# Sixteen expert-row slots for the last tile's weighted sums, and a later spread of the context tile's sums

A Trainium2 kernel in raw Bass, reviewed for correctness before it was run.

## The reference

~~~python
import jax, jax.numpy as jnp
from jax import lax
import numpy as np
D_MODEL = 1024
BATCH = 1
SEQ = 128
DEPTH = 1
DEC_BATCH = 1
DEC_SEQ = 512
PAST_LEN = 256
GRID_W = 64
CONV_WIDTH = 512
CONV_K = 3
NA_HEADS = 8
NA_HEAD_DIM = 64
NA_WIDTH = NA_HEADS * NA_HEAD_DIM
WIN_H = 8
WIN_W = 16
COL_BLOCK = 16
COL_BAND = 32
PEER_HEADS = 8
PEER_KEY_DIM = 256
N_KEYS = 128
N_EXPERTS = N_KEYS * N_KEYS
PEER_TOPK = 16
PEER_BLOCK = 128
LN_EPS = 1e-5
NEG_INF = -1e30
ALPHA = (2 * DEPTH) ** 0.25
BETA = (8 * DEPTH) ** -0.25
IN_COLS = 3 * CONV_WIDTH + 3 * NA_WIDTH + 2 * D_MODEL
IN_SPLITS = (CONV_WIDTH, 2 * CONV_WIDTH, 3 * CONV_WIDTH,
             3 * CONV_WIDTH + NA_WIDTH, 3 * CONV_WIDTH + 2 * NA_WIDTH,
             3 * CONV_WIDTH + 3 * NA_WIDTH, 3 * CONV_WIDTH + 3 * NA_WIDTH + D_MODEL)
kernel_name = "hybrid_flow_shortconv_natten_peer_step"
def layer_norm(x, g, b):
    xf = x.astype(jnp.float32)
    mu = jnp.mean(xf, axis=-1, keepdims=True)
    var = jnp.mean(jnp.square(xf - mu), axis=-1, keepdims=True)
    y = (xf - mu) * lax.rsqrt(var + LN_EPS)
    return y.astype(x.dtype) * g + b
def short_conv(xc, bg, cg, conv_w):
    h = cg * xc
    n = h.shape[1]
    pad = CONV_K // 2
    hp = jnp.pad(h, ((0, 0), (pad, pad), (0, 0)))
    y = conv_w[0] * hp[:, 0:n]
    for i in range(1, CONV_K):
        y = y + conv_w[i] * hp[:, i:i + n]
    return bg * y
def context_attention(q, k, v):
    s = jnp.einsum('bqhd,bkhd->bhqk', q, k).astype(jnp.float32) * (NA_HEAD_DIM ** -0.5)
    p = jax.nn.softmax(s, axis=-1).astype(v.dtype)
    return jnp.einsum('bhqk,bkhd->bqhd', p, v)
def neighbourhood_attention(q, k, v, k_ctx, v_ctx, rpb):
    b, n, h, dh = q.shape
    rows = n // GRID_W
    kh = min(WIN_H, rows)
    n_cb = GRID_W // COL_BLOCK
    r = np.arange(rows)
    row_start = np.clip(r - kh // 2, 0, rows - kh)
    row_idx = row_start[:, None] + np.arange(kh)[None, :]
    col = np.arange(GRID_W)
    col_start = np.clip(col - WIN_W // 2, 0, GRID_W - WIN_W).reshape(n_cb, COL_BLOCK)
    qcol = col.reshape(n_cb, COL_BLOCK)
    band_start = np.clip(np.arange(n_cb) * COL_BLOCK - WIN_W // 2, 0, GRID_W - COL_BAND)
    band_idx = band_start[:, None] + np.arange(COL_BAND)[None, :]
    in_win = ((band_idx[:, None, :] >= col_start[:, :, None]) &
              (band_idx[:, None, :] < col_start[:, :, None] + WIN_W))
    dr = row_idx - r[:, None] + (WIN_H - 1)
    dc = np.clip(band_idx[:, None, :] - qcol[:, :, None], -(WIN_W - 1), WIN_W - 1) + (WIN_W - 1)
    bias = rpb.astype(jnp.float32)[:, dr[:, None, None, :, None], dc[None, :, :, None, :]]
    bias = jnp.where(jnp.asarray(in_win)[None, None, :, :, None, :], bias, NEG_INF)
    qg = q.reshape(b, rows, n_cb, COL_BLOCK, h, dh)
    kg = k.reshape(b, rows, GRID_W, h, dh)
    vg = v.reshape(b, rows, GRID_W, h, dh)
    k_band = kg[:, row_idx][:, :, :, band_idx]
    v_band = vg[:, row_idx][:, :, :, band_idx]
    scale = NA_HEAD_DIM ** -0.5
    s_win = jnp.einsum('brjqhd,brijkhd->bhrjqik', qg, k_band).astype(jnp.float32) * scale + bias[None]
    s_ctx = jnp.einsum('brjqhd,bchd->bhrjqc', qg, k_ctx).astype(jnp.float32) * scale
    n_win = kh * COL_BAND
    s = jnp.concatenate([s_win.reshape(s_win.shape[:5] + (n_win,)), s_ctx], axis=-1)
    p = jax.nn.softmax(s, axis=-1).astype(v.dtype)
    p_win = p[..., :n_win].reshape(s_win.shape)
    p_ctx = p[..., n_win:]
    o = (jnp.einsum('bhrjqik,brijkhd->brjqhd', p_win, v_band) +
         jnp.einsum('bhrjqc,bchd->brjqhd', p_ctx, v_ctx))
    return o.reshape(b, n, h, dh)
def peer(x, w_query, sub_keys, expert_u, expert_v):
    b, n, d = x.shape
    t = b * n
    xt = x.reshape(t, d)
    q = (xt @ w_query).reshape(t, PEER_HEADS, 2, PEER_KEY_DIM // 2)
    s = jnp.einsum('thpd,hpkd->thpk', q, sub_keys).astype(jnp.float32)
    s_half, i_half = lax.top_k(s, PEER_TOPK)
    cand = s_half[:, :, 0, :, None] + s_half[:, :, 1, None, :]
    cand_idx = i_half[:, :, 0, :, None] * N_KEYS + i_half[:, :, 1, None, :]
    top_s, top_pos = lax.top_k(cand.reshape(t, PEER_HEADS, PEER_TOPK * PEER_TOPK), PEER_TOPK)
    experts = jnp.take_along_axis(cand_idx.reshape(t, PEER_HEADS, PEER_TOPK * PEER_TOPK), top_pos, axis=-1)
    gates = jax.nn.softmax(top_s, axis=-1).astype(x.dtype)
    hk = PEER_HEADS * PEER_TOPK
    nb = -(-t // PEER_BLOCK)
    pad = nb * PEER_BLOCK - t
    xb = jnp.pad(xt, ((0, pad), (0, 0))).reshape(nb, PEER_BLOCK, d)
    eb = jnp.pad(experts.reshape(t, hk), ((0, pad), (0, 0))).reshape(nb, PEER_BLOCK, hk)
    gb = jnp.pad(gates.reshape(t, hk), ((0, pad), (0, 0))).reshape(nb, PEER_BLOCK, hk)
    def apply_block(args):
        xs, es, gs = args
        u = expert_u[es]
        vv = expert_v[es]
        a = jax.nn.gelu(jnp.einsum('tkd,td->tk', u, xs), approximate=False)
        return jnp.einsum('tk,tkd->td', gs * a, vv)
    y = lax.map(apply_block, (xb, eb, gb)).reshape(nb * PEER_BLOCK, d)[:t]
    return y.reshape(b, n, d)
def layer(x, cond, k_ctx, v_ctx, w_ada, b_ada, w_in, conv_w, w_conv_out, w_na_out, rpb, w_o,
          ln1_g, ln1_b, w_query, sub_keys, expert_u, expert_v, ln2_g, ln2_b):
    b, n, _ = x.shape
    mods = (jax.nn.silu(cond) @ w_ada + b_ada)[:, None, :]
    sh1, sc1, ga1, sh2, sc2, ga2 = jnp.split(mods, 6, axis=-1)
    u = x * (1 + sc1) + sh1
    xc, bg, cg, q, k, v, g_conv, g_na = jnp.split(u @ w_in, IN_SPLITS, axis=-1)
    y_conv = short_conv(xc, bg, cg, conv_w)
    q = q.reshape(b, n, NA_HEADS, NA_HEAD_DIM)
    k = k.reshape(b, n, NA_HEADS, NA_HEAD_DIM)
    v = v.reshape(b, n, NA_HEADS, NA_HEAD_DIM)
    if k_ctx is None:
        y_na = context_attention(q, k, v)
    else:
        y_na = neighbourhood_attention(q, k, v, k_ctx, v_ctx, rpb)
    y_na = y_na.reshape(b, n, NA_WIDTH)
    merged = (jax.nn.sigmoid(g_conv) * (y_conv @ w_conv_out) +
              jax.nn.sigmoid(g_na) * (y_na @ w_na_out))
    x = layer_norm(ALPHA * x + ga1 * (merged @ w_o), ln1_g, ln1_b)
    u2 = x * (1 + sc2) + sh2
    x = layer_norm(ALPHA * x + ga2 * peer(u2, w_query, sub_keys, expert_u, expert_v), ln2_g, ln2_b)
    return x, k, v
def setup_inputs(seed: int = 0) -> dict:
    key = jax.random.key(seed)
    ks = jax.random.split(key, 24)
    def nrm(k, shape, s):
        return jax.random.normal(k, shape, jnp.float32) * s
    cache_shape = (DEC_BATCH, DEPTH, PAST_LEN, NA_HEADS, NA_HEAD_DIM)
    return {
        'x_prompt': nrm(ks[0], (BATCH, SEQ, D_MODEL), 1.0),
        'x_sample': nrm(ks[1], (DEC_BATCH, DEC_SEQ, D_MODEL), 1.0),
        'cache_k': nrm(ks[2], cache_shape, 1.0),
        'cache_v': nrm(ks[3], cache_shape, 1.0),
        'c': nrm(ks[4], (DEC_BATCH, D_MODEL), 1.0),
        'c_ctx': nrm(ks[5], (D_MODEL,), 1.0),
        'w_ada': nrm(ks[6], (DEPTH, D_MODEL, 6 * D_MODEL), 0.5 * D_MODEL ** -0.5),
        'b_ada': nrm(ks[7], (DEPTH, 6 * D_MODEL), 0.02),
        'w_in': nrm(ks[8], (DEPTH, D_MODEL, IN_COLS), D_MODEL ** -0.5),
        'conv_w': nrm(ks[9], (DEPTH, CONV_K, CONV_WIDTH), CONV_K ** -0.5),
        'w_conv_out': nrm(ks[10], (DEPTH, CONV_WIDTH, D_MODEL), CONV_WIDTH ** -0.5),
        'w_na_out': nrm(ks[11], (DEPTH, NA_WIDTH, D_MODEL), NA_WIDTH ** -0.5),
        'rpb': nrm(ks[12], (DEPTH, NA_HEADS, 2 * WIN_H - 1, 2 * WIN_W - 1), 0.1),
        'w_o': nrm(ks[13], (DEPTH, D_MODEL, D_MODEL), BETA * D_MODEL ** -0.5),
        'ln1_g': 1.0 + nrm(ks[14], (DEPTH, D_MODEL), 0.02),
        'ln1_b': nrm(ks[15], (DEPTH, D_MODEL), 0.02),
        'w_query': nrm(ks[16], (DEPTH, D_MODEL, PEER_HEADS * PEER_KEY_DIM), D_MODEL ** -0.5),
        'sub_keys': nrm(ks[17], (DEPTH, PEER_HEADS, 2, N_KEYS, PEER_KEY_DIM // 2), (PEER_KEY_DIM // 2) ** -0.5),
        'expert_u': nrm(ks[18], (DEPTH, N_EXPERTS, D_MODEL), D_MODEL ** -0.5),
        'expert_v': nrm(ks[19], (DEPTH, N_EXPERTS, D_MODEL), BETA),
        'ln2_g': 1.0 + nrm(ks[20], (DEPTH, D_MODEL), 0.02),
        'ln2_b': nrm(ks[21], (DEPTH, D_MODEL), 0.02),
    }
def reference(x_prompt, x_sample, cache_k, cache_v, c, c_ctx, w_ada, b_ada, w_in, conv_w,
              w_conv_out, w_na_out, rpb, w_o, ln1_g, ln1_b, w_query, sub_keys, expert_u,
              expert_v, ln2_g, ln2_b):
    h_ctx = x_prompt
    h_lat = x_sample
    new_k, new_v = [], []
    for l in range(DEPTH):
        params = (w_ada[l], b_ada[l], w_in[l], conv_w[l], w_conv_out[l], w_na_out[l], rpb[l],
                  w_o[l], ln1_g[l], ln1_b[l], w_query[l], sub_keys[l], expert_u[l], expert_v[l],
                  ln2_g[l], ln2_b[l])
        h_ctx, k_l, v_l = layer(h_ctx, c_ctx[None, :], None, None, *params)
        new_k.append(k_l)
        new_v.append(v_l)
        h_lat, _, _ = layer(h_lat, c, cache_k[:, l], cache_v[:, l], *params)
    new_cache_k = jnp.stack(new_k, axis=1)
    new_cache_v = jnp.stack(new_v, axis=1)
    return (h_ctx, h_lat, new_cache_k, new_cache_v)
_drawn_inputs = setup_inputs
def setup_inputs(seed=0):
    import zlib
    import numpy as np
    out = dict(_drawn_inputs(seed))
    spreads = {}
    factors = {'cache_k': 7.762, 'cache_v': 6.773, 'rpb': 64.0, 'ln2_g': 8.702, 'ln2_b': 8.108}
    for name, (base, spread) in spreads.items():
        noise = np.random.default_rng([zlib.crc32(name.encode()), seed]).standard_normal(out[name].shape)
        drawn = base * np.exp(spread * noise) if base else spread * noise
        out[name] = __import__('jax').numpy.asarray(drawn.astype(out[name].dtype))
    for name, factor in factors.items():
        out[name] = (out[name] * factor).astype(out[name].dtype)
    return out
~~~

## The kernel before

This version passed the check below.

Parts that the change does not touch are left out, as marked.

~~~python
from contextlib import ExitStack
import numpy as np
import concourse.bass as bass
from concourse import mybir
ALU = mybir.AluOpType
ACT = mybir.ActivationFunctionType
AX = mybir.AxisListType.X
F32 = mybir.dt.float32
U32 = mybir.dt.uint32
P = 128
D = 1024
KD = D // P
CTX, LAT = 128, 512
NT = CTX + LAT
TILES = NT // P
SECTIONS = ((0, CTX), (CTX, LAT))
GRID_W, ROWS = 64, 8
PAST = 256
HEADS, HD = 8, 64
WIN_W, COL_BLOCK, COL_BAND = 16, 16, 32
WIDE = COL_BLOCK + COL_BAND
BLOCKS = GRID_W // COL_BLOCK
RPB_H, RPB_W = 15, 31
PEER_HEADS, TOPK, NKEYS = 8, 16, 128
HK = PEER_HEADS * TOPK
CAND = TOPK * TOPK
GROUP = 8
GROUPS = HK // GROUP
SCALE = HD ** -0.5
ALPHA = 2.0 ** 0.25
EPS = 1e-5
NEG = -1e30
LOWEST = -3.0e38
HALF = 512
MERGE = ("gconv", "gna", "branch")
WSLOTS = 3
SUMMED_LATE = (3, 4)
QUAD = P // 4
LAG = 2
BAND_START = [min(max(j * COL_BLOCK - WIN_W // 2, 0), GRID_W - COL_BAND) for j in range(BLOCKS)]
MASK_OF = [0, 1, 1, 2]
# ... lines 42 to 64 left out
PROJ = (0, 2, 1, 5, 3, 4)
PROJ_AT = tuple(range(6)) + tuple(6 + 4 * n for n in range(7))
PROJ_CTX, PROJ_ALL = 6, PROJ_AT[-1]
# ... lines 68 to 73 left out
UNITS = units()
NU = len(UNITS)
# ... lines 76 to 81 left out
def backbone(nc, x_prompt, x_sample, xT, ck_T, cache_v, c_T, w_ada, b_ada, w_in, convw_T, w_conv_out,
# ... lines 83 to 85 left out
    mods_d = nc.dram_tensor("mods_d", (2, 6 * D), F32, kind="Internal").ap()
    x1_d = nc.dram_tensor("x1_d", (NT, D), F32, kind="Internal").ap()
    u2_d = nc.dram_tensor("u2_d", (NT, D), F32, kind="Internal").ap()
    def rows(prompt, sample, e):
        return prompt[0] if e == 0 else sample[0, (e - 1) * P:e * P, :]
    with ExitStack() as ctx:
        def sem(name):
            return ctx.enter_context(nc.semaphore(name))
        arena = ctx.enter_context(nc.sbuf_tensor("arena", [P, 53184], F32))
        psum = ctx.enter_context(nc.psum_tensor("psum", [P, 8 * HALF], F32))
# ... lines 96 to 105 left out
        W = [at(4096 * i, KD, HALF) for i in range(WSLOTS)] + [at(31744, KD, HALF)]
        UR = [at(12288 + 1024 * i, D) for i in range(GROUP)]
        UT = at(20480, KD, NT)
        Aq, Bk, Cy = at(25600, 4, NT), at(28160, 4, NT), at(30720, 4, NT)
        YNA = [at(33280, 4, CTX), at(33792, 4, LAT)]
        CT = [at(33792, 4, CTX), at(35840, 4, LAT)]
        VB = at(35840, 2 * BLOCKS, HALF)
        MODS = at(35840, 6 * D)[0:2, :]
        SILP = at(12288, KD, QUAD)
        PARTS4 = [at(12544 + HALF * i, HALF) for i in range(2)]
        CK = at(39936, 4, PAST)
        CV = at(40960, 2, HALF)
        WB = at(41984, HEADS, ROWS, WIDE)
        SK = at(45056, 2 * PEER_HEADS, NKEYS)
        V = [at(17408, 1, HALF), at(33792, TILES - 1, HALF)]
        KTOK = at(17920, HALF)
        S = [[at(12288 + HALF * i, HALF) for i in range(2)], [at(8192 + HALF * i, HALF) for i in range(3)]]
        PT = [[at(13312 + HALF * i, HALF) for i in range(2)], [at(10240 + HALF * i, HALF) for i in range(2)]]
        PRM = [[at(12288 + 1024 * i, D) for i in range(5)],
               [at(35840 + 1024 * i, D) for i in range(5)]]
        XB = [at(17408, D), at(43008, D)]
        SG = [at(35328, 2, CTX), at(44032, 2, LAT)]
        MT = [at(33792, KD, CTX), at(25600, KD, LAT)]
        QT = [[at(o + 4 * P * i, 4, P) for i in range(2)] for o in (34816, 25600)]
        XR = [at(18432, D)] + [at(40960 + 1024 * (e % 2), D) for e in range(1, TILES)]
        U2 = [at(19456, D)] + [at(29696 + 1024 * (e % 2), D) for e in range(1, TILES)]
        CANDS = [at(12288 if e == 0 else 29696, PEER_HEADS, CAND) for e in range(TILES)]
        EQ = [at(14336 if e == 0 else 40960, PEER_HEADS, CAND) for e in range(TILES)]
        LATE = {e: at(35840 + 2048 * i, 4, HALF) for i, e in enumerate(SUMMED_LATE)}
        VR = [UR] + [[at(1024 * i, D) for i in range(GROUP)]] * (TILES - 1)
        U2B = [at(47104, D), at(43008, D)] + [at(20480 + 1024 * (e % 2), D) for e in range(2, TILES)]
        X1B = [at(22528 + 1024 * i, D) for i in range(2)]
        PRM2 = [at(24576, D), at(31744, D), at(32768, D)]
        YR = [at(33792 + 1024 * i, D) for i in range(2)]
        small = [47104]
        def keep(*shape):
            v = at(small[0], *shape)
            small[0] += int(np.prod(shape))
            return v
        VAL = [keep(2 * PEER_HEADS * TOPK)] + [at(27648 + 256 * i, 2 * PEER_HEADS * TOPK) for i in range(TILES - 1)]
        IDXS = [keep(2 * PEER_HEADS * TOPK).bitcast(U32)] + [at(28672 + 256 * i, 2 * PEER_HEADS * TOPK).bitcast(U32)
                                                             for i in range(TILES - 1)]
        SW = keep(4, NKEYS)
        IDN, ZERO, PICKROW = keep(P), keep(HALF), keep(QUAD, QUAD)
        IDXF = keep(2 * PEER_HEADS * TOPK)
        EID, EIDF = [keep(HK).bitcast(U32) for _ in range(2)], [keep(HK) for _ in range(2)]
        EIDT = [keep(P).bitcast(U32) for _ in range(2)]
        WT = [keep(P) for _ in range(2)]
        GATE, WTOK, DOTS = [keep(HK) for _ in range(2)], keep(HK), [keep(HK) for _ in range(2)]
        WCOL = [keep(4, QUAD), keep(4, QUAD)]
        DOT, NUM = keep(GROUP), [keep(GROUP).bitcast(U32) for _ in range(2)]
        MODT, CONVW, MASK, IOTA = keep(16, 2), keep(4, 3), keep(3, COL_BAND), keep(TOPK)
        CT2, SIL, SEL = keep(KD, 2), keep(KD, 2), keep(2)
        NMAX, RSUM, RINV = keep(3, 4), keep(3, 4), keep(3, 4)
        STAT, MV, RSTD = keep(12), keep(2), keep(2)
        SMAX, TOPS, GSUM = keep(HK), keep(PEER_HEADS, TOPK), keep(PEER_HEADS)
        POS, PA, AF, BF = keep(HK).bitcast(U32), keep(HK).bitcast(U32), keep(HK), keep(HK)
        assert small[0] <= 53184, small[0]
        w_land = [sem(f"w_land{i}") for i in range(WSLOTS + 1)]
        part_land = [[sem(f"{kind}_land{c}") for c in range(4)] for kind in MERGE]
        consts_in, x_in, bias_in, ctx_in = sem("consts_in"), sem("x_in"), sem("bias_in"), sem("ctx_in")
        bada_in, keys_in = sem("bada_in"), sem("keys_in")
        cond_in, ada_out, ada_summed = sem("cond_in"), sem("ada_out"), sem("ada_summed")
        silu_step, ada_done, mod_added, modt_done, modt_ready = (
            sem("silu_step"), sem("ada_done"), sem("mod_added"), sem("modt_done"), sem("modt_ready"))
        u_ready, mods_out = sem("u_ready"), sem("mods_out")
        proj_done, proj_out, conv_step = sem("proj_done"), sem("proj_out"), sem("conv_step")
        kt_done, kt_out, cache_out, band_in = sem("kt_done"), sem("kt_out"), sem("cache_out"), sem("band_in")
        sc_done, s_scaled, win_step, max_done, exp_done = (
# ... lines 175 to 186 left out
        x1_in, u2_in = [sem("x1_in0"), sem("x1_in1")], [sem("u2_in0"), sem("u2_in1")]
        prm2_in, u_land, v_land = sem("prm2_in"), [sem(f"u_land{i}") for i in range(GROUP)], [
            sem(f"v_land{i}") for i in range(GROUP)]
        num_ready, u_free, v_free, dots_out, cols_ready = (
            sem("num_ready"), sem("u_free"), sem("v_free"), sem("dots_out"), sem("cols_ready"))
        gelu_done, weighed, rank_done, rank_out = sem("gelu_done"), sem("weighed"), sem("rank_done"), sem("rank_out")
# ... lines 193 to 218 left out
        def weights(pe, key):
            pe.wait_ge(w_land[slot_of[key]], landed[key])
            return W[slot_of[key]]
        def merge_weights(pe, kind, s, hf, c):
            if hf == 0:
                return weights(pe, (kind, s, 0))
# ... lines 225 to 232 left out
        def all_stored(eng):
            for i in range(2):
                eng.wait_ge(store_out[i], 32 * len(range(i, TILES, 2)))
        block = ctx.enter_context(nc.Block())
        @block.sync
        def _(sp):
            def load_u2(e):
                if e >= 3:
                    sp.wait_ge(u_free, HK * (e - 1) + GROUP)
                sp.dma_start(U2B[e], u2_d[e * P:(e + 1) * P, :]).then_inc(u2_in[e % 2], 16)
            for key in loads:
# ... lines 244 to 272 left out
                if kind == "ada":
                    sp.dma_start(dst, w_cols(w_ada[0], key[1] * HALF)).then_inc(done, 16)
                elif kind == "in":
                    sp.dma_start(dst, w_cols(w_in[0], key[2] * HALF)).then_inc(done, 16)
                elif kind == "gconv":
                    sp.dma_start(dst, w_cols(w_in[0], (6 + key[2]) * HALF)).then_inc(done, 16)
                elif kind == "gna":
                    sp.dma_start(dst, w_cols(w_in[0], (8 + key[2]) * HALF)).then_inc(done, 16)
                elif kind == "branch":
                    sp.dma_start(dst[:, 0:4, :], w_cols(w_conv_out[0], key[2] * HALF)).then_inc(done, 16)
                    sp.dma_start(dst[:, 4:8, :], w_cols(w_na_out[0], key[2] * HALF)).then_inc(done, 16)
                elif kind == "out":
                    sp.dma_start(dst, w_cols(w_o[0], key[2] * HALF)).then_inc(done, 16)
                else:
                    sp.dma_start(dst, w_cols(w_query[0], key[2] * HALF)).then_inc(done, 16)
            def load_x1(e):
                if e >= 2:
# ... lines 290 to 297 left out
            load_u2(1)
            sp.wait_ge(q_done, 4 * TILES)
            load_x1(0)
            load_u2(2)
# ... lines 302 to 314 left out
            for i in range(2):
                sp.wait_ge(y_out[i], 16 * len(range(i, TILES, 2)))
            sp.wait_ge(cache_out, 32)
        @block.gpsimd
        def _(pool):
# ... lines 320 to 325 left out
            pool.dma_start(SK, sub_keys_T).then_inc(keys_in, 16)
            pool.dma_start(PICKROW, pickrow_in.partition_broadcast(P)).then_inc(pick_in, 16)
            length = rpb_rows.shape[1]
            for r in range(ROWS):
                for h in range(HEADS):
                    src = bass.AP(rpb_rows.tensor, h * RPB_H * RPB_W + (ROWS - 1 - r) * RPB_W,
                                  [[length, COL_BLOCK], [RPB_W, ROWS], [1, WIDE]])
                    pool.dma_start(WB[r * COL_BLOCK:(r + 1) * COL_BLOCK, h], src).then_inc(bias_in, 16)
# ... lines 334 to 336 left out
            for t in range(2):
                pool.dma_start(CV[:, t, :], cache_v[0, 0, t * P:(t + 1) * P].rearrange("t h d -> t (h d)")
                               ).then_inc(ctx_in, 16)
            for c in range(4):
                pool.dma_start(CK[:, c, :], ck_T[c * P:(c + 1) * P, :]).then_inc(ctx_in, 16)
            pool.wait_ge(proj_out, 4)
            pool.dma_start(new_v[0, 0].rearrange("t h d -> t (h d)"), V[0][:, 0, :]).then_inc(cache_out, 16)
            pool.wait_ge(kt_out, 1)
            pool.dma_start(new_k[0, 0].rearrange("t h d -> t (h d)"), KTOK).then_inc(cache_out, 16)
            def fetch(side, table, b0, source, slots):
                own = slice(b0, b0 + 4)
                pool.tensor_copy(NUM[side][:, own], source).then_inc(num_ready, 1)
                pool.wait_ge(num_ready, 1)
                pool.sem_clear(num_ready)
                for b in range(b0, b0 + 4):
                    land = (u_land, v_land)[side][b]
                    pool.indirect_dma_start(slots[b], None, table[0], bass.IndirectOffsetOnAxis(
                        ap=NUM[side][:, b:b + 1], axis=0)).then_inc(land, 16)
            def stretch(n, u=None, v=None):
                with pool.Fori(0, n) as g:
                    for b0 in (0, 4):
                        if u:
                            e, g0 = u
                            pool.wait_ge(u_free, GROUP * g + (HK * e + GROUP * g0 + b0 + 4))
                            fetch(0, expert_u, b0, EID[e % 2][:, bass.ds(GROUP * g + (GROUP * g0 + b0), 4)], UR)
                        if v:
                            e, g0 = v
                            pool.wait_ge(v_free, GROUP * g + (HK * e + GROUP * g0 + b0 + 4))
                            fetch(1, expert_v, b0, EIDT[e % 2][:, bass.ds(GROUP * g + (GROUP * g0 + b0), 4)], VR[e])
                            pool.wait_ge(rank_out, 2 * e + 2)
                            w = WT[e % 2][:, bass.ds(GROUP * g + (GROUP * g0 + b0), 4)]
                            row = PICKROW[:, bass.ds(2 * g + (2 * g0 + b0 // 4), 1), :]
                            pool.tensor_tensor(WCOL[b0 // 4], w.unsqueeze(2).to_broadcast([P, 4, QUAD]),
                                               row.to_broadcast([P, 4, QUAD]), ALU.mult).then_inc(cols_ready, 1)
            def routed(e):
                pool.wait_ge(pick_step, PICKS * (e + 1))
            routed(0)
            pool.wait_ge(store_out[0], 32)
            pool.dma_start(U2B[0], u2_d[0:P, :]).then_inc(ctx_u2_in, 16)
            stretch(GROUPS, u=(0, 0))
            pool.wait_ge(rank_out, 1)
            pool.wait_ge(pick_in, 16)
            pool.wait_ge(u_free, HK + GROUP)
            stretch(GROUPS, v=(0, 0))
            pool.wait_ge(v_free, HK + GROUP)
            routed(1)
            stretch(GROUPS, u=(1, 0))
            routed(2)
            stretch(LAG, u=(2, 0))
            pool.wait_ge(q_done, 4 * TILES)
            for e in range(1, TILES):
                pool.wait_ge(rank_out, 2 * e + 1)
                more = e + 1 < TILES
                stretch(GROUPS - LAG, u=(e + 1, LAG) if more else None, v=(e, 0))
                more = e + 2 < TILES
                if more:
                    routed(e + 2)
                stretch(LAG, u=(e + 2, 0) if more else None, v=(e, GROUPS - LAG))
        @block.tensor
        def _(pe):
            def ada(g):
                w = weights(pe, ("ada", g))
                if g >= 2:
                    pe.wait_ge(ada_out, g - 1)
                for k in range(KD):
                    j = k % 4
                    mm = pe.matmul(bank(6 + g % 2)[QUAD * j:QUAD * (j + 1), :], SILP[:, k, :], w[:, k, :],
                                   start=k < 4, stop=k >= 4, tile_position=(0, QUAD * j))
                mm.then_inc(ada_done, 1)
            def ada_sum(g):
                pe.wait_ge(ada_out, g + 1)
                if g >= 2:
# ... lines 409 to 495 left out
            def mix(n):
# ... lines 497 to 518 left out
                mm.then_inc(pv_done, 1)
            def attention(lo, hi):
                for n in range(lo, hi + 3):
                    if n < hi:
# ... lines 523 to 525 left out
                    if n >= lo + 3:
                        mix(n - 3)
                pe.wait_ge(po_out, outputs_upto(hi - 1))
            def rank_banks(e):
                return (4, 5) if e == 0 else (2, 3)
            def sum_banks(e):
                return bank(6 - 2 * (e % 2), 2)
            def rank_numbers(e):
                pe.wait_ge(pick_step, PICKS * (e + 1))
                if e >= 1:
                    pe.wait_ge(rank_out, 2 * e)
                pe.transpose(bank(rank_banks(e)[0])[:, 0:P], EIDF[e % 2], IDN).then_inc(rank_done, 1)
            def rank_weights(e):
                pe.wait_ge(weighed, e + 1)
                pe.transpose(bank(rank_banks(e)[1])[:, 0:P], WTOK, IDN).then_inc(rank_done, 1)
            def open_sums(e):
                y = sum_banks(e)
                if e >= 2:
                    pe.wait_ge(fin_step, FIN * (e - 2) + 1)
                for hf in range(2):
                    mm = pe.matmul(y[:, hf * HALF:(hf + 1) * HALF], ZERO[:, 0:P], ZERO, start=True, stop=False)
                if e == 0:
                    mm.then_inc(v_free, GROUP)
            def sum_groups(e, lo, hi):
                y = sum_banks(e)
                with pe.Fori(lo, hi) as g:
                    for b0 in (0, 4):
                        pe.wait_ge(cols_ready, 2 * g + (2 * GROUPS * e + b0 // 4 + 1))
                        for j in range(4):
                            pe.wait_ge(v_land[b0 + j], 16 * GROUPS * e + 16 * g + 16)
                        for hf in range(2):
                            for j in range(4):
                                mm = pe.matmul(y[QUAD * j:QUAD * (j + 1), hf * HALF:(hf + 1) * HALF],
                                               WCOL[b0 // 4][:, j, :], VR[e][b0 + j][:, hf * HALF:(hf + 1) * HALF],
                                               start=False, stop=False, tile_position=(0, QUAD * j))
                        mm.then_inc(v_free, 4)
            def close_sums(e):
                y = sum_banks(e)
                for hf in range(2):
                    mm = pe.matmul(y[:, hf * HALF:(hf + 1) * HALF], ZERO[:, 0:P], ZERO, start=False, stop=True)
                mm.then_inc(y_done, 1)
            def section(s):
                t0, n_tok = SECTIONS[s]
                tok = slice(t0, t0 + n_tok)
                summed = [0]
                def context_sums(n):
                    sum_groups(0, summed[0], summed[0] + n)
                    summed[0] += n
                for hf in range(2):
                    for c in range(4):
                        d = 8 * s + 4 * hf + c
                        if d >= 1:
                            pe.wait_ge(sig_out, d)
                        col = slice(c * P, (c + 1) * P)
                        wc = merge_weights(pe, "gconv", s, hf, c)
                        for k in range(KD):
                            pe.matmul(bank(0)[:, 0:n_tok], wc[:, k, col], UT[:, k, tok], start=k == 0, stop=k == KD - 1)
                        wn = merge_weights(pe, "gna", s, hf, c)
                        for k in range(KD):
                            mm = pe.matmul(bank(1)[:, 0:n_tok], wn[:, k, col], UT[:, k, tok], start=k == 0,
                                           stop=k == KD - 1)
                        mm.then_inc(gates_done, 1)
                        if d >= 10:
                            context_sums(1)
                        if d >= 1:
                            pe.wait_ge(merge_step, 2 * d - 1)
                        wb = merge_weights(pe, "branch", s, hf, c)
                        for k in range(4):
                            pe.matmul(bank(2)[:, 0:n_tok], wb[:, k, col], Cy[:, k, tok], start=k == 0, stop=k == 3)
                        for k in range(4):
                            mm = pe.matmul(bank(3)[:, 0:n_tok], wb[:, 4 + k, col], YNA[s][:, k, :], start=k == 0,
                                           stop=k == 3)
                        mm.then_inc(merge_done, 1)
                        if d == 8:
                            rank_weights(0)
                        if d >= 9:
                            context_sums(1)
                pe.wait_ge(merge_step, 16 * (s + 1))
                tiles = (0,) if s == 0 else (1, 2, 3, 4)
                def turn_u2(e):
                    pe.wait_ge(ln_step, LNS * (e + 1))
                    if e >= 1:
                        pe.wait_ge(ut_out, e)
                    for k in range(KD):
                        mm = pe.transpose(bank(4, 2)[:, k * P:(k + 1) * P],
                                          U2[e][:, k * P:(k + 1) * P], IDN)
                    mm.then_inc(ut_done, 1)
                for e in tiles:
                    loc = slice((e - tiles[0]) * P, (e - tiles[0] + 1) * P)
                    if e >= 3:
                        pe.wait_ge(ln_step, LNS * (e - 2) + 1)
                    for hf in range(2):
                        w = weights(pe, ("out", s, hf))
                        for k in range(KD):
                            mm = pe.matmul(bank(2 * (e % 2) + hf), MT[s][:, k, loc], w[:, k, :], start=k == 0,
                                           stop=k == KD - 1)
                    mm.then_inc(wo_done, 1)
                    if e > tiles[0]:
                        turn_u2(e - 1)
                    if s == 1 and e < tiles[-1]:
                        context_sums(1)
                if s == 0:
                    turn_u2(0)
# ... lines 629 to 639 left out
                        mm = pe.matmul(bank(2 + i % 2)[:, c * P:(c + 1) * P], QT[s][i % 2][:, c, :],
                                       SK[:, 4 * (i % 4) + c, :], start=True, stop=True)
                    mm.then_inc(ss_done, 1)
                for i in range(4 * tiles[0], 4 * tiles[-1] + 4):
                    e, qg = divmod(i, 4)
                    w = weights(pe, ("query", s, qg))
                    pe.wait_ge(ut_out, e + 1)
                    if i >= 2:
                        pe.wait_ge(q_out, i - 1)
                    for c in range(4):
                        for k in range(KD):
                            mm = pe.matmul(bank(i % 2)[:, c * P:(c + 1) * P], w[:, k, c * P:(c + 1) * P],
                                           UT[:, k, e * P:(e + 1) * P], start=k == 0, stop=k == KD - 1)
                    mm.then_inc(q_done, 1)
                    if i == 4:
                        turn_u2(tiles[-1])
                    if i > 4 * tiles[0]:
                        key_scores(i - 1)
                    if i == 4:
                        close_sums(0)
                key_scores(4 * tiles[-1] + 3)
                assert s == 0 or summed[0] == GROUPS
            attention(0, 2)
            section(0)
            for n in range(6):
                project(1, n)
            attention(2, NU)
            rank_numbers(0)
            open_sums(0)
            section(1)
            pe.wait_ge(ss_out, 4 * len(SUMMED_LATE))
            rank_numbers(1)
            rank_weights(1)
            for e in range(1, TILES):
                open_sums(e)
                sum_groups(e, 0, GROUPS - 1)
                if e + 1 < TILES:
                    rank_numbers(e + 1)
                    rank_weights(e + 1)
                sum_groups(e, GROUPS - 1, GROUPS)
                close_sums(e)
        @block.scalar
        def _(act):
            for dst, src in ((CT2, c_T), (SEL, sel_in), (IDN, ident_in)):
                act.dma_start(dst, src).then_inc(cond_in, 16)
            act.wait_ge(cond_in, 48)
            act.activation(SIL, CT2, ACT.Sigmoid).then_inc(silu_step, 1)
            def take_partial(g):
                act.wait_ge(ada_done, g + 1)
                if g >= 2:
                    act.wait_ge(ada_summed, g - 1)
                act.activation(PARTS4[g % 2], bank(6 + g % 2), ACT.Copy).then_inc(ada_out, 1)
            for g in range(4):
                take_partial(g)
            for i in range(PROJ_CTX):
                if 1 <= i <= 4:
                    take_partial(2 + 2 * i)
                    take_partial(3 + 2 * i)
# ... lines 698 to 760 left out
            def gate_exponents(e):
                act.wait_ge(pick_step, PICKS * e + SUB_AT)
                act.activation(SMAX, SMAX, ACT.Exp).then_inc(gexp_done, 1)
            def attention(lo, hi):
                for n in range(lo, hi + 3):
                    if n < hi:
# ... lines 767 to 773 left out
            def weigh(e):
                act.wait_ge(dots_out, GROUPS * (e + 1))
                if e >= 1:
                    act.wait_ge(rank_done, 2 * e)
                act.activation(WTOK, DOTS[e % 2], ACT.Gelu).then_inc(gelu_done, 1)
            def take_rank(e, n):
                dst, b = ((EIDT, WT)[n][e % 2], (4 if e == 0 else 2) + n)
                act.wait_ge(rank_done, 2 * e + n + 1)
                if e >= 2:
                    act.wait_ge(v_free, HK * (e - 1) + GROUP)
                act.activation(dst.rearrange("p (i j) -> p j i", j=4),
                               bank(b)[:, 0:P].rearrange("p (j i) -> p j i", j=4), ACT.Copy).then_inc(rank_out, 1)
            def load_x(e):
                act.dma_start(XB[min(e, 1)], rows(x_prompt, x_sample, e)).then_inc(xb_in, 16)
            def section(s):
# ... lines 789 to 794 left out
                for n, row in ((0, own[:, 2 * D:3 * D]), (1, ln1_g[0:1, :]), (2, ln1_b[0:1, :]),
                               (3, own[:, 4 * D:5 * D]), (4, own[:, 3 * D:4 * D])):
                    act.dma_start(PRM[s][n], row.partition_broadcast(P)).then_inc(prm_in[s], 16)
                for i in range(8):
                    d = 8 * s + i
# ... lines 800 to 856 left out
        def _(dve):
            def layer_norm(step, base, out, gain, shift, sqrt_sem, sqrt_count):
                for hf in range(2):
                    dve.bn_stats(STAT[:, 6 * hf:6 * hf + 6], out[:, hf * HALF:(hf + 1) * HALF]).then_inc(step, 1)
                dve.wait_ge(step, base + 2)
                dve.bn_aggr(MV, STAT).then_inc(step, 1)
                dve.wait_ge(step, base + 3)
                dve.tensor_scalar(MV[:, 1:2], MV[:, 1:2], EPS, None, ALU.add).then_inc(step, 1)
                dve.wait_ge(sqrt_sem, sqrt_count)
                dve.reciprocal(RSTD[:, 1:2], RSTD[:, 0:1]).then_inc(step, 1)
                dve.wait_ge(step, base + 5)
                dve.tensor_scalar(out, out, MV[:, 0:1], RSTD[:, 1:2], ALU.subtract, ALU.mult).then_inc(step, 1)
                dve.wait_ge(step, base + 6)
                dve.tensor_tensor(out, out, gain, ALU.mult).then_inc(step, 1)
                dve.wait_ge(step, base + 7)
                dve.tensor_tensor(out, out, shift, ALU.add).then_inc(step, 1)
            dve.memset(ZERO, 0.0).then_inc(zero_set, 1)
            dve.memset(SILP, 0.0).then_inc(silu_step, 1)
            dve.wait_ge(silu_step, 2)
            dve.tensor_tensor(SILP[:, :, 0:2], SIL, CT2, ALU.mult).then_inc(silu_step, 1)
            dve.wait_ge(bada_in, 16)
            def add_mods(g):
# ... lines 879 to 883 left out
            dve.wait_ge(mod_added, 4)
            dve.tensor_scalar(MODS[:, D:2 * D], MODS[:, D:2 * D], 1.0, None, ALU.add).then_inc(mod_added, 1)
            dve.wait_ge(modt_done, 1)
            dve.tensor_copy(MODT, bank(5)[:, 0:32].rearrange("p (a b) -> p a b", b=2)).then_inc(modt_ready, 1)
# ... lines 888 to 896 left out
            def convolve(s):
                (t0, n_tok), base, ct = SECTIONS[s], 14 * s, CT[s]
                own = slice(t0, t0 + n_tok)
                dve.wait_ge(proj_out, PROJ_AT[6 * s + 3])
                dve.tensor_tensor(Aq[:, :, own], Aq[:, :, own], Bk[:, :, own], ALU.mult).then_inc(conv_step, 1)
                dve.wait_ge(conv_step, base + 1)
                for c in range(4):
                    dve.tensor_scalar(ct[:, c, :], Aq[:, c, own], CONVW[:, c, 1:2], None, ALU.mult).then_inc(conv_step, 1)
                dve.wait_ge(conv_step, base + 5)
                for c in range(4):
# ... lines 907 to 914 left out
                dve.wait_ge(conv_step, base + 13)
                dve.tensor_tensor(Cy[:, :, own], Cy[:, :, own], ct, ALU.mult).then_inc(conv_step, 1)
            dve.wait_ge(consts_in, 48)
            convolve(0)
            for g in range(8, 12):
                add_mods(g)
            dve.wait_ge(mod_added, 13)
            dve.tensor_scalar(MODS[:, 4 * D:5 * D], MODS[:, 4 * D:5 * D], 1.0, None, ALU.add).then_inc(mod_added, 1)
            def window(n):
                kind, a, j, par = UNITS[n]
                if kind == "lat":
# ... lines 926 to 933 left out
                    dve.scalar_tensor_tensor(v, bank(n % 2)[:, 0:PAST].rearrange("p (r c) -> p r c", c=COL_BAND), SCALE,
                                             WB[:, h, :, off:off + COL_BAND], ALU.mult, ALU.add).then_inc(win_step, 1)
                    dve.wait_ge(win_step, 2 * (n - 2) + 1)
                    mask = MASK[:, MASK_OF[j]:MASK_OF[j] + 1, :].to_broadcast([P, ROWS, COL_BAND])
# ... lines 938 to 943 left out
            def normalise(n):
# ... lines 945 to 948 left out
                for i in range(parts):
                    v = s_buf(n)[:, i * (HALF // parts):(i + 1) * (HALF // parts)]
                    dve.tensor_scalar(v, v, RINV[:, n % 3, i:i + 1], None, ALU.mult).then_inc(norm_done, 1)
            def dot_products(e, g, b0, n):
                for b in range(b0, b0 + n):
                    dve.wait_ge(u_land[b], 16 * GROUPS * e + 16 * g + 16)
                    dve.tensor_tensor_reduce(UR[b], UR[b], U2B[e], 1.0, 0.0, ALU.mult, ALU.add,
                                             DOT[:, b:b + 1]).then_inc(u_free, 1)
            def keep_dots(e, g):
                dve.wait_ge(u_free, GROUP * g + (HK * e + 2 * GROUP))
                dve.tensor_copy(DOTS[e % 2][:, bass.ds(GROUP * g, GROUP)], DOT).then_inc(dots_out, 1)
                dve.wait_ge(dots_out, GROUPS * e + g + 1)
            def attention(lo, hi):
                for n in range(lo, hi + 1):
                    if n < hi:
# ... lines 964 to 971 left out
            def route(e, part):
# ... lines 973 to 980 left out
                step = [base + ROUTE_AT[part]]
                def done(ins):
                    step[0] += 1
                    ins.then_inc(pick_step, 1)
# ... lines 985 to 1044 left out
            def section(s):
                n_tok = SECTIONS[s][1]
                tiles = (0,) if s == 0 else (1, 2, 3, 4)
                for i in range(8):
# ... lines 1049 to 1052 left out
                    dve.tensor_tensor(sg, sg, bank(2, 2).rearrange("p (a b) -> p a b", a=2)[:, :, 0:n_tok],
                                      ALU.mult).then_inc(merge_step, 1)
                    dve.wait_ge(merge_step, 2 * d + 1)
                    dve.tensor_tensor(MT[s][:, i, :], sg[:, 0, :], sg[:, 1, :], ALU.add).then_inc(merge_step, 1)
                for e in tiles:
# ... lines 1058 to 1062 left out
                    if e >= 3:
                        dve.wait_ge(store_out[e % 2], 32 * (e // 2))
                    dve.tensor_tensor(xr, bank(2 * (e % 2), 2), PRM[s][0], ALU.mult).then_inc(ln_step, 1)
                    dve.wait_ge(ln_step, base + 1)
                    dve.scalar_tensor_tensor(xr, xb, ALPHA, xr, ALU.mult, ALU.add).then_inc(ln_step, 1)
                    dve.wait_ge(ln_step, base + 2)
                    layer_norm(ln_step, base + 2, xr, PRM[s][1], PRM[s][2], sqrt_done, e + 1)
                    dve.wait_ge(ln_step, base + 10)
                    dve.tensor_tensor(u2, xr, PRM[s][3], ALU.mult).then_inc(ln_step, 1)
                    dve.wait_ge(ln_step, base + 11)
                    dve.tensor_tensor(u2, u2, PRM[s][4], ALU.add).then_inc(ln_step, 1)
# ... lines 1074 to 1099 left out
            def finish(e):
# ... lines 1101 to 1105 left out
                if e >= 2:
                    dve.wait_ge(y_out[e % 2], 16 * (e // 2))
                dve.tensor_tensor(yr, bank(6 - 2 * (e % 2), 2), PRM2[0], ALU.mult).then_inc(fin_step, 1)
                dve.wait_ge(fin_step, base + 1)
                dve.scalar_tensor_tensor(yr, X1B[e % 2], ALPHA, yr, ALU.mult, ALU.add).then_inc(fin_step, 1)
                dve.wait_ge(fin_step, base + 2)
                layer_norm(fin_step, base + 2, yr, PRM2[1], PRM2[2], fsqrt_done, e + 1)
            def groups(e, lo, hi):
                if lo == hi:
                    return
# ... lines 1116 to 1118 left out
            def weigh(e):
                dve.wait_ge(gelu_done, e + 1)
                dve.tensor_tensor(WTOK, WTOK, GATE[e % 2], ALU.mult).then_inc(weighed, 1)
            def choose(e):
                for qg in range(4):
# ... lines 1124 to 1128 left out
            choose(0)
            dve.memset(DOT, 0.0).then_inc(u_free, GROUP)
            dve.wait_ge(u_free, GROUP)
            dve.wait_ge(ctx_u2_in, 16)
            groups(0, 0, CTX_GROUPS[0])
# ... lines 1134 to 1163 left out
FINISHED_IN = {1: (), 2: (0,), 3: (1,), 4: (2,), 5: (3, 4)}
LNS = 12
FIN = 10
SUB_AT = 2 + 5 * PEER_HEADS + 1
ROUTE_AT = (0, 2 + PEER_HEADS, 2 + 3 * PEER_HEADS, SUB_AT, SUB_AT + 7, SUB_AT + 10, SUB_AT + 15)
PARTS = len(ROUTE_AT) - 1
PICKS = ROUTE_AT[-1]
CTX_GROUPS = (4, 7)
_OUTS = [((1, CTX, D), "y_prompt"), ((1, LAT, D), "y_sample"), ((1, 1, CTX, HEADS, HD), "new_k"),
         ((1, 1, CTX, HEADS, HD), "new_v")]
def kernel(**inputs):
# ... lines 1175 to 1181 left out
    laid = {
# ... lines 1183 to 1193 left out
        "sel_in": _np.tile(_np.eye(QUAD, 2, dtype=_np.float32), (4, 1)), "mask_in": window_mask(),
        "iota_in": _np.tile(_np.arange(TOPK, dtype=_np.float32), (P, 1)),
# ... lines 1196 to 1199 left out
    for name, a in laid.items():
        a = _np.ascontiguousarray(a)
        arrays[f"in_{name}_dram"] = a
        args.append(nc.dram_tensor(f"in_{name}_dram", a.shape, _mybir.dt.from_np(a.dtype), kind="ExternalInput").ap())
    for shape, name in _OUTS:
        args.append(nc.dram_tensor(f"out_{name}_dram", shape, F32, kind="ExternalOutput").ap())
# ... lines 1206 to 1209 left out
~~~

## The change

The last tile has no successor whose `expert_u` rows need prefetching, so the eight `UR` slots stand idle while its `expert_v` rows are summed. The change lets that tile alternate between `UR` and `VR`, with four column buffers instead of two, so that gathers run up to sixteen rows ahead of the tensor engine. The context tile's sixteen groups are also redistributed: two move from the merge phase into the first query projections of the sample section, and its sums close one projection later.

~~~diff
--- before.py
+++ after.py
@@ -152,8 +152,9 @@
         EIDT = [keep(P).bitcast(U32) for _ in range(2)]
         WT = [keep(P) for _ in range(2)]
         GATE, WTOK, DOTS = [keep(HK) for _ in range(2)], keep(HK), [keep(HK) for _ in range(2)]
         WCOL = [keep(4, QUAD), keep(4, QUAD)]
+        LAST_COLS = [at(44032, 4, QUAD), at(44160, 4, QUAD)] + WCOL
         DOT, NUM = keep(GROUP), [keep(GROUP).bitcast(U32) for _ in range(2)]
         MODT, CONVW, MASK, IOTA = keep(16, 2), keep(4, 3), keep(3, COL_BAND), keep(TOPK)
         CT2, SIL, SEL = keep(KD, 2), keep(KD, 2), keep(2)
         NMAX, RSUM, RINV = keep(3, 4), keep(3, 4), keep(3, 4)
@@ -351,8 +352,23 @@
                 for b in range(b0, b0 + 4):
                     land = (u_land, v_land)[side][b]
                     pool.indirect_dma_start(slots[b], None, table[0], bass.IndirectOffsetOnAxis(
                         ap=NUM[side][:, b:b + 1], axis=0)).then_inc(land, 16)
+            def columns(e, cols, first, row):
+                w = WT[e % 2][:, bass.ds(first, 4)]
+                pick = PICKROW[:, bass.ds(row, 1), :]
+                pool.tensor_tensor(cols, w.unsqueeze(2).to_broadcast([P, 4, QUAD]), pick.to_broadcast([P, 4, QUAD]),
+                                   ALU.mult).then_inc(cols_ready, 1)
+            def last_sums():
+                e = TILES - 1
+                pool.wait_ge(u_free, HK * TILES + GROUP)
+                with pool.Fori(0, GROUPS // 2) as g:
+                    for k in range(4):
+                        first, b0 = 2 * GROUP * g + 4 * k, 4 * (k % 2)
+                        pool.wait_ge(v_free, 2 * GROUP * g + (HK * e + 4 * k - 4))
+                        fetch(k // 2, expert_v, b0, EIDT[e % 2][:, bass.ds(first, 4)], UR if k < 2 else VR[e])
+                        pool.wait_ge(rank_out, 2 * e + 2)
+                        columns(e, LAST_COLS[k], first, 4 * g + k)
             def stretch(n, u=None, v=None):
                 with pool.Fori(0, n) as g:
                     for b0 in (0, 4):
                         if u:
@@ -363,12 +379,9 @@
                             e, g0 = v
                             pool.wait_ge(v_free, GROUP * g + (HK * e + GROUP * g0 + b0 + 4))
                             fetch(1, expert_v, b0, EIDT[e % 2][:, bass.ds(GROUP * g + (GROUP * g0 + b0), 4)], VR[e])
                             pool.wait_ge(rank_out, 2 * e + 2)
-                            w = WT[e % 2][:, bass.ds(GROUP * g + (GROUP * g0 + b0), 4)]
-                            row = PICKROW[:, bass.ds(2 * g + (2 * g0 + b0 // 4), 1), :]
-                            pool.tensor_tensor(WCOL[b0 // 4], w.unsqueeze(2).to_broadcast([P, 4, QUAD]),
-                                               row.to_broadcast([P, 4, QUAD]), ALU.mult).then_inc(cols_ready, 1)
+                            columns(e, WCOL[b0 // 4], GROUP * g + (GROUP * g0 + b0), 2 * g + (2 * g0 + b0 // 4))
             def routed(e):
                 pool.wait_ge(pick_step, PICKS * (e + 1))
             routed(0)
             pool.wait_ge(store_out[0], 32)
@@ -386,9 +399,12 @@
             pool.wait_ge(q_done, 4 * TILES)
             for e in range(1, TILES):
                 pool.wait_ge(rank_out, 2 * e + 1)
                 more = e + 1 < TILES
-                stretch(GROUPS - LAG, u=(e + 1, LAG) if more else None, v=(e, 0))
+                if not more:
+                    last_sums()
+                    break
+                stretch(GROUPS - LAG, u=(e + 1, LAG), v=(e, 0))
                 more = e + 2 < TILES
                 if more:
                     routed(e + 2)
                 stretch(LAG, u=(e + 2, 0) if more else None, v=(e, GROUPS - LAG))
@@ -558,8 +574,25 @@
                                 mm = pe.matmul(y[QUAD * j:QUAD * (j + 1), hf * HALF:(hf + 1) * HALF],
                                                WCOL[b0 // 4][:, j, :], VR[e][b0 + j][:, hf * HALF:(hf + 1) * HALF],
                                                start=False, stop=False, tile_position=(0, QUAD * j))
                         mm.then_inc(v_free, 4)
+            def last_groups(lo, hi):
+                e = TILES - 1
+                y = sum_banks(e)
+                with pe.Fori(lo // 2, hi // 2) as g:
+                    for k in range(4):
+                        slots, land = (UR, u_land) if k < 2 else (VR[e], v_land)
+                        done = 16 * GROUPS * (TILES if k < 2 else e)
+                        b0 = 4 * (k % 2)
+                        pe.wait_ge(cols_ready, 4 * g + (2 * GROUPS * e + k + 1))
+                        for j in range(4):
+                            pe.wait_ge(land[b0 + j], 16 * g + (done + 16))
+                        for hf in range(2):
+                            for j in range(4):
+                                mm = pe.matmul(y[QUAD * j:QUAD * (j + 1), hf * HALF:(hf + 1) * HALF],
+                                               LAST_COLS[k][:, j, :], slots[b0 + j][:, hf * HALF:(hf + 1) * HALF],
+                                               start=False, stop=False, tile_position=(0, QUAD * j))
+                        mm.then_inc(v_free, 4)
             def close_sums(e):
                 y = sum_banks(e)
                 for hf in range(2):
                     mm = pe.matmul(y[:, hf * HALF:(hf + 1) * HALF], ZERO[:, 0:P], ZERO, start=False, stop=True)
@@ -584,9 +617,9 @@
                         for k in range(KD):
                             mm = pe.matmul(bank(1)[:, 0:n_tok], wn[:, k, col], UT[:, k, tok], start=k == 0,
                                            stop=k == KD - 1)
                         mm.then_inc(gates_done, 1)
-                        if d >= 10:
+                        if d >= 11:
                             context_sums(1)
                         if d >= 1:
                             pe.wait_ge(merge_step, 2 * d - 1)
                         wb = merge_weights(pe, "branch", s, hf, c)
@@ -597,9 +630,9 @@
                                            stop=k == 3)
                         mm.then_inc(merge_done, 1)
                         if d == 8:
                             rank_weights(0)
-                        if d >= 9:
+                        if 9 <= d < 15:
                             context_sums(1)
                 pe.wait_ge(merge_step, 16 * (s + 1))
                 tiles = (0,) if s == 0 else (1, 2, 3, 4)
                 def turn_u2(e):
@@ -654,9 +687,11 @@
                     if i == 4:
                         turn_u2(tiles[-1])
                     if i > 4 * tiles[0]:
                         key_scores(i - 1)
-                    if i == 4:
+                    if i in (4, 5):
+                        context_sums(1)
+                    if i == 5:
                         close_sums(0)
                 key_scores(4 * tiles[-1] + 3)
                 assert s == 0 or summed[0] == GROUPS
             attention(0, 2)
@@ -671,13 +706,15 @@
             rank_numbers(1)
             rank_weights(1)
             for e in range(1, TILES):
                 open_sums(e)
-                sum_groups(e, 0, GROUPS - 1)
                 if e + 1 < TILES:
+                    sum_groups(e, 0, GROUPS - 1)
                     rank_numbers(e + 1)
                     rank_weights(e + 1)
-                sum_groups(e, GROUPS - 1, GROUPS)
+                    sum_groups(e, GROUPS - 1, GROUPS)
+                else:
+                    last_groups(0, GROUPS)
                 close_sums(e)
         @block.scalar
         def _(act):
             for dst, src in ((CT2, c_T), (SEL, sel_in), (IDN, ident_in)):
~~~

## The check

The check is the build for the chip, then a run in the instruction-level simulator with its race detector on. The run must end, and the outputs must be finite and agree with the reference within bounds. The ways it can end:

A. it passes
B. a data race: two accesses to the same memory (SBUF, PSUM or DRAM) that nothing orders, a PSUM bank conflict among them
C. a semaphore race: a wait that different increments can meet, or an increment or clear that is not ordered with a wait and can change what the wait sees
D. deadlock or hang: instructions wait on each other for ever, whether the build finds the cycle, the simulator stops, or the run times out
E. NaN or inf turns up in an output or on the way
F. wrong values: finite, but they differ from the reference by more than the check allows
G. a read of memory that was never written or still holds another tile's data, or an access out of bounds
H. the build refuses the kernel: no space, an operand or instruction that the hardware rules do not allow, or a check of the builder such as low-precision accumulation
I. the chip stops the program with an error

## The review, before the run

**`v_free` in `last_sums`.** After tiles 0 to 3 it stands at 8 + 4·128 = 520.
- Slot set k of trip g was last read by half-group 4(g−1)+k. That half-group finishes at 520 + 4(4(g−1)+k+1) = 508 + 16g + 4k.
- The wait `2 * GROUP * g + (HK * e + 4 * k - 4)` is exactly that number.
- At g=0, k=2 waits for 516 and k=3 for 520. Those are tile 3's last readers of `VR[0:4]` with `WCOL[0]`, and of `VR[4:8]` with `WCOL[1]`.
- At g=0, k=0 and k=1 are not protected by `v_free`. They rest on the `u_free` wait.

**`UR` handover from DVE.** The memset of `DOT` adds 8 to `u_free` and 640 dot products add one each, giving 648. `pool.wait_ge(u_free, HK * TILES + GROUP)` asks for 648, so every in-place access to `UR` is over. These dot products need nothing from `last_sums`: all `u` gathers of tile 4 are issued before it. PE also needs `weighed` ≥ 5 before tile 3's last group. No cycle.

**Landing counts.** `u_land[b]` has 16·16·5 = 1280 before the new gathers, and `v_land[b]` has 16·16·4 = 1024. `done` gives 1280 for k<2 and 1024 otherwise, and each trip adds 16. Only one gather per semaphore is in flight, because the refill waits for the read that waited for the landing: PE's, or DVE's at the first refill of `UR`. That meets the rule in the Trainium skill, "DMA: Bandwidth & Descriptors", of one semaphore per slot in flight.

**`NUM`.** `NUM[0]` and `NUM[1]` are rewritten only after the gathers that read their offsets have landed and been consumed. This follows from the same waits.

**`cols_ready`.** 128 increments precede the last tile. PE waits for 128 + 4g + k + 1, in the order Pool writes.

**Address of the new columns.** 44032..44288 lies inside `SG[1]` (44032..45056) and the old `WB`. `U2B[1]` and `XB[1]` end at 44032, `EQ` ends at 43008, and `SK` starts at 45056. PE passes `merge_step` ≥ 32 before the sample query projections, and Pool has waited for `q_done` ≥ 20. The last sigmoid and merge accesses are therefore ordered before Pool's first write. This is the place that deserves the least trust, since some code is left out, but every buffer declaration shown clears it.

**Indices.** `first` = 16g + 4k ends at 124, plus 4 = 128. `row` = 4g + k ends at 31. Both name half-group 4g+k, which matches the permuted `EIDT` and `WT`. Slot `b0+j` still pairs with column j.

**`EIDT` and `WT`.** `rank_out` ≥ 9 precedes the fetch and ≥ 10 precedes `columns`. ACT's overwrite guard is unchanged.

**PSUM.** Tile 4 sums in banks 6 and 7, after `open_sums(4)` waits for tile 2's first finish step. The opening zero matmul covers both banks, and later matmuls accumulate without the start flag, as the Trainium skill's "PSUM — Partial Sum Buffer" requires. `last_groups` keeps the accumulation order, so numerics do not move.

**Context sums.** Old count: 6+7+3 = 16. New count: d=11..15 gives 5, d=9..14 gives 6, the tile loop 3, and i=4,5 gives 2, which is 16. In the context section i stops at 3, so the new branch cannot fire there. `close_sums(0)` follows the sixteenth group in iteration 5.

**Deadlock from the delay.** Pool holds tile 1's `u` gathers until `v_free` ≥ 136. Tile 1's dot products need its routing, and that needs key scores from i=4..7. Nothing PE waits for up to i=5 depends on those gathers. Banks 0 to 5 serve queries, scores and transposes there, so 6 and 7 are not contended.

**Build.** The loop body has sixteen gathers, as many as the combined `u` and `v` stretch. A few more dynamic offsets are computed, a small risk for registers.

Chances: A 89%, B 4%, C 1%, D 2%, E 0.5%, F 1%, G 0.5%, H 1.5%, I 0.5%.

Forecast: A

## The result

The version passed the check.

## Why

The last tile's sums run over 32 half-groups, numbered m = 4g + k, in a ring of sixteen row slots and four column buffers. The counts below keep that ring in order.

**Refilling a slot.** `open_sums(0)` gives `v_free` 8, and each tile adds 32 × 4 = 128, so it holds 520 when tile 4 starts. The previous reader of set k in trip g is half-group 4(g−1)+k, which ends at 508 + 16g + 4k. The wait `pool.wait_ge(v_free, 2 * GROUP * g + (HK * e + 4 * k - 4))` names that value. With `- 8`, Pool could refill a slot one half-group too early, while the tensor engine may still read it. With `+ 12`, Pool would wait for half-group m before the code that issues its gathers and columns, and the tensor engine would wait for those. Both variants: not run.

**First use of `UR` by the new loop.** Here the `v_free` wait is only 508 for k=0. That is reached after 29 half-groups of tile 3, before `rank_weights(4)` has forced tile 4's dot products to be complete. The line that protects the rows is `pool.wait_ge(u_free, HK * TILES + GROUP)`: 8 from the memset of `DOT` plus 640 dot products make 648. Without it, a gather could land in a slot where DVE still multiplies in place, unless the left-out order on the scalar engine puts `weigh(4)` before the `take_rank(4, 0)` that Pool's wait for `rank_out` ≥ 9 needs (not run).

**Landing.** `u_land` has served five tiles of 16 gathers per slot (1280) and `v_land` four (1024). `done = 16 * GROUPS * (TILES if k < 2 else e)` keeps the two bases apart. With 1024 for both, the `u_land` waits would end at 1152 and pass at once, so the tensor engine could read rows before they land. With 1280 for both, `v_land` could reach 1152 at most, below its first wait of 1296, and the run would hang. Both: not run.

**Columns.** `cols_ready` starts tile 4 at 128. Pool adds one per half-group in the order in which the tensor engine waits for `4 * g + (2 * GROUPS * e + k + 1)`. The slice start is 4m and the row is m, so weights, expert numbers and pick row name the same half-group.

**New column addresses.** `LAST_COLS[0]` and `[1]` cover 44032 to 44288, inside `SG[1]`. The tensor engine passes `merge_step` ≥ 32 before the sample queries, and Pool has passed `pool.wait_ge(q_done, 4 * TILES)`, so the old use is over. Among the declarations printed, no later buffer covers that range.

**Context groups.** The new split is 5 (d = 11 to 15), 6 (d = 9 to 14), 3 in the tile loop and 2 at i = 4 and 5, which is 16. `close_sums(0)` follows the sixteenth. Banks 6 and 7 hold these sums, while queries, scores and transposes there use banks 0 to 5.

**What is not settled.** No run isolates any of these lines. Whether the DVE schedule would tolerate `close_sums(0)` at a still later projection depends on left-out lines. No timing is shown, so any gain from the longer run-ahead is not run.

## On a chip

Nothing shown ran on a chip, so neither the speed of sixteen gathers ahead nor the agreement of the values there is settled. One known hazard looks covered by the code: the Trainium skill's "GPSIMD Engine Reference" says that successive Pool instructions do not order the eight cores, but the copy into `NUM` is followed by a wait on `num_ready` before the gather. The column products read `WT`, written by the scalar engine, and `PICKROW`, loaded by DMA, each behind its own wait.

## The review in hindsight

The forecast was right. The deciding step was the formula for the slot's last reader, 508 + 16g + 4k, matched against the wait for every k. With it came the observation that the first trip of k=0 and k=1 is "not protected by `v_free`" and rests on `u_free`, whose 648 the review then counted out.

Two places were thinner than they read. The review did not show that the `u_free` wait is necessary: 508 comes before `rank_weights(4)`, and whether the earlier wait for `rank_out` ≥ 9 already covers `UR` depends on the scalar engine's order, which is left out.

In the deadlock paragraph, "Nothing PE waits for up to i=5 depends on those gathers" traces the gathers but not `finish(0)`, which depends on the later `close_sums(0)`. `FINISHED_IN`, with `2: (0,)`, suggests that DVE reaches that step only in tile 2's phase, but the lines that use it are left out.

## What to carry to other kernels

When idle buffers are lent to a second stage, treat the first trip separately: the steady-state wait may cover only the readers that its semaphore counts, so check that the old owner's last access is ordered by a completed count as well. Recompute every semaphore base from the increments already made, since a landing count carried over from an earlier stage can make a wait pass at once. Give each reused slot one landing semaphore with one transfer in flight, and wait for the full count. When work moves between loop trips, add up the shares again and check that the closing step still follows the last of them.
